# A change to a kernel

A Trainium2 kernel in Tile. Each change is traced through the code before it is run; then its result is given, and at the end why.

## The inputs

From the reference program:

~~~python
D_MODEL = 1024
BATCH = 1
SEQ = 256
DEPTH = 2
GRID_W = 64
CTX_LEN = 256
F32 = jnp.float32
HY_W = 384
HY_ORDER = 2
HY_SHORT = 3
HY_EMB = 33
HY_HID = 64
RET_HEADS = 6
RET_DH = 64
RET_W = RET_HEADS * RET_DH
RET_CHUNK = 64
ROPE_BASE = 10000.0
ML_HEADS = 4
ML_DH = 64
ML_W = ML_HEADS * ML_DH
ML_SHORT = 3
ML_CHUNK = 64
MIX_W = HY_W + RET_W + ML_W
N_BRANCH = 3
HY_OFF = 0
RET_OFF = HY_OFF + 3 * HY_W
ML_OFF = RET_OFF + 4 * RET_W
MLG_OFF = ML_OFF + 4 * ML_W
GATE_OFF = MLG_OFF + 4 * ML_HEADS
N_IN = GATE_OFF + N_BRANCH * D_MODEL
D_FF = ((8 * D_MODEL // 3 + 127) // 128) * 128
N_EXPERTS = 8
TOP_K = 2
N_DENSE = (DEPTH + 1) // 2
N_MOE = DEPTH // 2
EPS = 1e-6
kernel_name = 'hybrid_hyena_retnet_mlstm_moe_dit'
~~~

## The kernel

This version passes the check below. Parts that the changes do not touch are left out, as marked.

~~~python
import math
from collections import deque
from contextlib import ExitStack, contextmanager
import numpy as np
import concourse.bass as bass
import concourse.tile as tile
from concourse import mybir
from concourse._compat import with_exitstack
F32 = mybir.dt.float32
F32R = mybir.dt.float32r
BF16 = mybir.dt.bfloat16
I32 = mybir.dt.int32
# ... lines 13 to 19 left out
T = 256
# ... lines 21 to 34 left out
def m_rows():
    tiles = [g * Q + o + c0 + np.arange(P) for o in (0, 256) for c0 in (0, P) for g in range(4)]
    tiles += [g * Q + 512 + 64 * (g % 2) + np.arange(P) for g in range(4)]
    tiles += [np.concatenate([(g + 1) * Q + 512 + np.arange(64), g * Q + 640 + np.arange(64)]) for g in (0, 2)]
    return np.concatenate(tiles)
# ... lines 40 to 46 left out
    _off += KD * _w
IN_ELEMS = _off
IN_AT = {n: (w, o) for n, _, w, o in IN_CHUNKS}
BRANCHES = ((2, 768, 2), (0, 0, 3), (1, 384, 3))
MOD_PARTS = [(l, s) for l in range(2) for s in range(6) if l or s >= 2]
FF_CHUNKS = [(i * 384, 384) for i in range(7)] + [(2688, 128)]
COLS = {}
_off = 0
for _n, _w in (
    ("hv", 3), ("hx1", 3), ("hx2", 3), ("rq", 3), ("rk", 3), ("rg", 3), ("mq", 2), ("mk", 2), ("mo", 2),
    ("gate", 24), ("bmod", 48), ("gmix", 8), ("gffn", 8), ("hconv", 27), ("mconv", 12), ("skip", 6),
    ("fb1", 1), ("fb2", 1),
):
    COLS[_n] = (_off, _w)
    _off += _w
NCOL = _off
ROWS = {}
_off = 0
for _n, _w in (("rv", 384), ("mv", 256), ("mgb", 16), ("mgb2", 16), ("rdec", 12), ("hdec", 1536)):
    ROWS[_n] = (_off, _w)
    _off += _w
NROW = _off
def host_layout(inp):
    a = {k: np.asarray(v) for k, v in inp.items()}
    f = np.float32
    out = {}
    xt = np.concatenate([a["x"][0], a["ctx"][0]], 0).T
    out["xt"] = xt.reshape(KD, P, 2 * T).transpose(1, 0, 2)
    cc = np.stack([a["c"][0], a["c_ctx"]], 0)
    out["cc"] = cc.reshape(2, KD, P).transpose(2, 1, 0)
    def kblock(w, c0, n):
        k = w.shape[0] // P
        return w[:, c0:c0 + n].reshape(k, P, n).transpose(1, 0, 2).reshape(P, k * n)
    wm = a["w_mod"].reshape(2, KD, P, 6144).transpose(0, 2, 1, 3)
    out["wm0"] = np.stack([wm[0][:, :, s * 512:s * 512 + 512] for s in range(4)])
    out["wmod"] = np.stack([wm[l][:, :, s * 1024:s * 1024 + 1024] for l, s in MOD_PARTS])
    perm = [d * 8 + t * 4 + h for t in range(2) for d in range(2) for h in range(4)]
    win, wg, wout = [], [], []
    for l in range(2):
        parts = []
        for n, c0, w, _ in IN_CHUNKS:
            if n == "mv":
                w_mv = np.concatenate([a["w_in"][l][:, c0:c0 + 256], a["w_in"][l][:, 3712:3728][:, perm]], 1)
                blk = kblock(w_mv, 0, w)
            else:
                blk = kblock(a["w_in"][l], c0, w)
            parts.append(blk)
        win.append(np.concatenate(parts, 1))
        wg.append(np.concatenate([
            b for i, r0, kn in BRANCHES for j in range(4)
            for b in (kblock(a["w_in"][l], 3728 + i * 1024 + j * 256, 256),
                      kblock(a["w_up"][l][r0:r0 + kn * P], j * 256, 256))], 1))
        wout.append(np.concatenate([kblock(a["w_out"][l], j * 256, 256) for j in range(4)], 1))
    out["win"], out["wg"], out["wout"] = np.stack(win), np.stack(wg), np.stack(wout)
    def ff13(w1, w3, chunks):
        parts = []
        for c0, n in chunks:
            parts += [kblock(w1, c0, n), kblock(w3, c0, n)]
        return np.concatenate(parts, 1)
    out["ff13"] = ff13(a["ffn_w1"][0], a["ffn_w3"][0], FF_CHUNKS)
    w2 = a["ffn_w2"][0]
    out["ff2"] = np.concatenate(
        [kblock(w2[f0 * P:(f0 + fn) * P], j * 256, 256) for f0, fn in F_PARTS for j in range(4)], 1)
    steps = [np.concatenate([g * Q + o + np.arange(w) for g in range(4)]) for o, w in M_COLS]
    out["mo13"] = np.stack([np.concatenate([kblock(a[n][0, e][:, at], 0, len(at)) for at in steps for n in ("moe_w1", "moe_w3")], 1)
                            for e in range(NE)])
    rows = m_rows()
    out["mo2"] = np.stack([kblock(a["moe_w2"][0, e][rows], 0, D) for e in range(NE)])
    out["wr"] = kblock(a["moe_router"][0], 0, NE)
    cols, rows = [], []
    for l in range(2):
        b = a["b_in"][l]
        def col(v):
            return v.reshape(-1, P).T
        seg = {
            "hv": col(b[0:384]), "hx1": col(b[384:768]), "hx2": col(b[768:1152]),
            "rq": col(b[1152:1536]), "rk": col(b[1536:1920]), "rg": col(b[2304:2688]),
            "mq": col(b[2688:2944]), "mk": col(b[2944:3200]), "mo": col(b[3456:3712]),
            "gate": col(b[3728:]), "bmod": col(a["b_mod"][l]),
            "gmix": col(a["g_mix"][l]), "gffn": col(a["g_ffn"][l]),
# ... lines 127 to 133 stand in the diff
            b[1920:2304], b[3200:3456], b[3712:3728][perm],
            a["ml_gate_bias"][l].transpose(1, 0, 2).reshape(-1), a["ret_decay"][l].reshape(-1), a["hy_decay"][l]]))
    out["cols"], out["rows"] = np.stack(cols), np.stack(rows)
    out["f1"], out["f2"], out["f3"] = a["hy_f1"], a["hy_f2"], a["hy_f3"]
    out["tail"] = np.concatenate([a["g_final"], a["moe_router_b"][0]])
    b5 = np.zeros((P, 256), f)
    b5[0::32] = a["b_mod"][1][5120:].reshape(4, 256)
    out["b5"] = b5
    t = np.arange(T)
    k = np.arange(P)
    dft = []
    for odd in range(2):
        ang = np.pi * (((2 * k[None, :] + 1) * (2 * k[:, None] + odd)) % 1024) / 512.0
        dft += [np.cos(ang) / T, np.sin(ang) / T]
    ang = np.pi * (((2 * k[None, :] + 1) * (2 * k[:, None] + 1)) % 2048) / 1024.0
    cm, sm_, sg = np.cos(ang), np.sin(ang), np.where(k % 2, -1.0, 1.0)
    dft += [cm, sg[:, None] * sm_, sm_, sg[:, None] * cm]
    dft += [sm_ * sg[None, :], cm * sg[None, :]]
    out["dft"] = np.concatenate(dft, 1)
    pos = t.astype(f)
    bands = np.linspace(1e-4, 15, 16, dtype=f)
    z = (f(2.0 * np.pi) * pos / f(T))[:, None] * bands[None, :]
    tn = pos / f(T - 1)
    out["feats"] = np.concatenate([tn[:, None], np.cos(z), -np.sin(z)], -1).T
    inv = 1.0 / (10000.0 ** (np.arange(16) / 16.0))
    row, colid = t // 64, t % 64
    cos = np.zeros((64, T))
    sin = np.zeros((64, T))
    for half, ids in ((0, row), (1, colid)):
        g = ids[None, :] * inv[:, None]
        b0 = half * 32
        cos[b0:b0 + 16] = cos[b0 + 16:b0 + 32] = np.cos(g)
        sin[b0:b0 + 16] = -np.sin(g)
        sin[b0 + 16:b0 + 32] = np.sin(g)
    rope = np.concatenate([np.tile(cos, (2, 1)), np.tile(sin, (2, 1))], 1)
    p = np.arange(P)
    dl = np.arange(384)[None, :] - 128 - p[:, None]
    out["rtab"] = np.concatenate([rope, dl, np.maximum(dl, 0), np.broadcast_to(t + 1, (P, T))], 1)
    c = np.zeros((P, 8))
    for tt in range(2):
        c[:, tt] = 255 - (tt * P + p)
        c[:, 2 + tt] = tt * P + p
        c[:, 4 + tt] = -tn[tt::2]
    out["pcol"] = c
    eye = np.eye(P)
    rp = np.zeros((P, P))
    for m in range(P):
        q = m % 32
        rp[m - q + (q + 16) % 32, m] = 1.0
    le = (p[:, None] <= p[None, :]).astype(f)
    ge = (p[:, None] >= p[None, :]).astype(f)
    out["sq"] = np.stack([eye, rp, le, ge, NEG * (1 - le), NEG * (1 - ge), le - eye,
                          np.broadcast_to(p[None, :], (P, P))], 1)
    s8 = np.zeros((64, 8))
    for r in range(8):
        s8[32 * (r // 4) + r % 4, r] = 1.0
    out["sel"] = s8
    ms = np.zeros((P, 4))
    for g in range(4):
        ms[32 * g, g] = 1.0
    out["msel"] = ms
    return {k: np.ascontiguousarray(v, dtype=f) for k, v in out.items()}
N_MI = 10
FIRST = {'acp': 9, 'yp': 6, 'gtp': 4}
N_WMP = 2
SECOND = {'acp': 6, 'yp': 6, 'gtp': 2}
N_S5 = 5
N_K5 = 2
N_RO = 2
N_RA = 2
N_RM = 2
N_S3 = 6
N_R3 = 2
N_S2 = 3
N_WF2 = 3
N_WF = 5
N_WFY = 1
BANKS = {'mm': 3, 'pa': 2, 'pb': 2, 'pm': 1}
MERGE_BANKS = (('mm',), ('mm', 'pb'), ('mm', 'pa', 'pb'))
LATER = (1000, 1500, 1000, 2600, 2400, 2000, 2600, 2000, 200, 3200, 600)
FILTER_AT = 1
FFN_BANKS = ('mm', 'pb')
# ... lines 216 to 230 left out
def kernel_body(ctx: ExitStack, tc: tile.TileContext, A, out):
    nc = tc.nc
    V, S, G, PE = nc.vector, nc.scalar, nc.gpsimd, nc.tensor
    def dbg(name, ap):
        if DBG is not None and name in DBG:
            nc.sync.dma_start(DBG[name], ap)
    cst = ctx.enter_context(tc.tile_pool(name="cst", bufs=1))
    smp = ctx.enter_context(tc.tile_pool(name="smp", bufs=2))
# ... lines 239 to 245 left out
    def open_weights(st, wf=2, wh=2):
        PL["wf"] = st.enter_context(tc.tile_pool(name="wfp", bufs=wf))
        PL["wh"] = st.enter_context(tc.tile_pool(name="whp", bufs=wh))
        PL["ring"] = [("wf",), ("wh",)]
        return st
    def open_moe(st):
        for n in ("h0", "h1", "y"):
            PL[n] = st.enter_context(tc.tile_pool(name=f"ps_{n}", bufs=1, space=PSUM))
        PL["px"] = st.enter_context(tc.tile_pool(name="ps_px", bufs=2, space=PSUM))
# ... lines 255 to 258 left out
    def bank(tag, name):
        return PL[tag].tile([P, 512], F32, name=name, tag=tag)
    def mm_ps(name):
        mm_at[0] += 1
        return bank(PL["mms"][mm_at[0] % len(PL["mms"])], name)
    def px(name):
        return bank("px" if "px" in PL else "pa", name)
    def const(name, src, shape, eng=None):
        t = cst.tile(list(shape), F32, name=name, tag=name)
        (eng or nc.sync).dma_start(t, src)
# ... lines 269 to 277 left out
        at = tc.cur_priority
# ... lines 279 to 284 left out
    def raw_piece(src, n, name, ring=None, after=None):
        w = (ring or PL["wf"]).tile([P, PL["slot"]], F32, name=f"{name}_f", tag="wf")
        if after is not None:
            G.tensor_copy(w[0:1, 0:1], after[0:1, 0:1].bitcast(F32))
        nc.sync.dma_start(w[:, :n], src)
        return w[:, :n // 2], w[:, n // 2:n]
    def piece(src, n, name):
        fp, hp_ = (PL[r[count_of[0] % len(r)]] for r in PL["ring"])
        count_of[0] += 1
        w = fp.tile([P, PL["slot"]], F32, name=f"{name}_f", tag="wf")
        nc.sync.dma_start(w[:, :n], src)
        wh = hp_.tile([P, PL["slot"]], F32R, name=f"{name}_h", tag="wh")
        wl = hp_.tile([P, PL["slot"]], F32R, name=f"{name}_l", tag="wl")
# ... lines 298 to 307 left out
    def chunk(src, off, k, c, name, cuts=None):
# ... lines 309 to 311 left out
        for i, kn in enumerate(cuts):
            res.order += [(k, i) for k in range(len(res), len(res) + kn) for i in (0, 1)]
            res.order += [(k, 2) for k in range(len(res), len(res) + kn)]
            h, l = piece(src[:, off + len(res) * c: off + (len(res) + kn) * c], kn * c, f"{name}_{i}")
# ... lines 316 to 318 left out
    def two_parts(src, hi, lo):
        S.activation(hi, src, AF.Copy)
        V.tensor_sub(lo, src, hi.bitcast(F32))
# ... lines 322 to 324 left out
    def mm3(ps, ws, acts, js=slice(None)):
        for n, (k, i) in enumerate(ws.order):
            w, a = term(ws[k], acts[k], i)
            PE.matmul(ps, w[:, js], a, start=(n == 0), stop=(n == len(ws.order) - 1))
    def mmo(name, ws, acts, nj, nt, m=P):
# ... lines 330 to 336 left out
        for n, (k, i) in enumerate(ws.order):
# ... lines 338 to 343 left out
    cc = const("cc", A["cc"], [P, KD, 2])
    cols = [const("cols0", A["cols"][0], [P, NCOL]), None]
# ... lines 346 to 358 left out
    def C(l, n, i=0, w=1):
        return cols[l][:, COLS[n][0] + i: COLS[n][0] + i + w]
    def rsqrt(v, shape, name, post=1.0):
        y = smp.tile(shape, F32, name=f"{name}_y", tag=f"{name}_y")
        t = smp.tile(shape, F32, name=f"{name}_t", tag=f"{name}_t")
        hv = smp.tile(shape, F32, name=f"{name}_hv", tag=f"{name}_hv")
# ... lines 365 to 374 left out
    def log_sigmoid(x, shape, name):
        e = smp.tile(shape, F32, name=f"{name}_e", tag=f"{name}_e")
        s = smp.tile(shape, F32, name=f"{name}_s", tag=f"{name}_s")
        q = smp.tile(shape, F32, name=f"{name}_q", tag=f"{name}_q")
        r = smp.tile(shape, F32, name=f"{name}_r", tag=f"{name}_r")
# ... lines 380 to 394 left out
        modT.append(cst.tile([P, 48, 2], F32, name=f"modT{l}", tag=f"modT{l}"))
        a_mix.append(cst.tile([P, KD, 2], F32, name=f"amix{l}", tag=f"amix{l}"))
        a_ffn.append(cst.tile([P, KD, 2], F32, name=f"affn{l}", tag=f"affn{l}"))
    row5 = cst.tile([P, 256], F32, name="row5", tag="row5")
    def mod_gain(l, part, k0, n):
        for p_, gname, dst in ((1, "gmix", a_mix), (4, "gffn", a_ffn)):
            if p_ == part:
                V.scalar_tensor_tensor(dst[l][:, k0:k0 + n], modT[l][:, 8 * part + k0:8 * part + k0 + n], 1.0,
                                       C(l, gname, k0, n).unsqueeze(2).to_broadcast([P, n, 2]), op0=ALU.add, op1=ALU.mult)
    def mod_first(s, tiles):
        pm = bank("pm", f"mod0_{s}") if s % 2 else mm_ps(f"mod0_{s}")
        for k in range(KD):
            wt = tiles[k](f"wm0_{s}_{k}")
            nc.sync.dma_start(wt, A["wm0"][s, :, k])
            for g in range(4):
                PE.matmul(pm[32 * g:32 * g + 32, 0:P], sT[:, k], wt[:, g * P:g * P + P], start=(k == 0), stop=(k == KD - 1))
        rows = smp.tile([P, 256], F32, name=f"modrow{s}", tag="modrow")
        S.activation(rows[:, 0:P], pm[:, 0:P], AF.Copy)
        PE.transpose(pm[:, P:2 * P], rows[:, 0:P], ident)
        V.tensor_tensor(modT[0][:, 4 * s:4 * s + 4], pm[:, P:2 * P].rearrange("p (g r) -> p g r", g=4)[:, :, 0:2],
                        C(0, "bmod", 4 * s, 4).unsqueeze(2).to_broadcast([P, 4, 2]), op=ALU.add)
        mod_gain(0, s // 2, 4 * (s % 2), 4)
    def mod_part(l, part, ring=None, after=None, spare=()):
        pm, spare = None, list(spare)
        for k in range(KD):
            src, name = A["wmod"][MOD_PARTS.index((l, part)), :, k], f"wm{l}_{part}_{k}"
            if spare and spare[0] is None:
                spare.pop(0)
                w = raw_piece(src, 1024, name, ring)
            elif spare:
                w = [spare.pop(0)(f"{name}_{i}") for i in range(2)]
                for i in range(2):
                    nc.sync.dma_start(w[i], src[:, i * 512:i * 512 + 512])
            else:
                w = raw_piece(src, 1024, name, ring, after)
            pm = bank("pm", f"mod{l}_{part}") if pm is None else pm
# ... lines 431 to 433 left out
            if k < KD - 1:
                yield True
        rows = smp.tile([P, 256], F32, name=f"modrow{l}_{part}", tag="modrow")
        if (l, part) == (1, 5):
            nc.sync.dma_start(rows, A["b5"])
            V.tensor_tensor(row5, pm[:, 0:256], rows, op=ALU.add)
            return
        S.activation(rows, pm[:, 0:256], AF.Copy)
        for c in range(2):
            PE.transpose(pm[:, 256 + c * P:256 + c * P + P], rows[:, c * P:c * P + P], ident)
        V.tensor_tensor(modT[l][:, 8 * part:8 * part + 8].rearrange("p (g c) r -> p g c r", g=4),
                        pm[:, 256:512].rearrange("p (c g r) -> p g c r", c=2, g=4)[:, :, :, 0:2],
                        C(l, "bmod", 8 * part, 8).rearrange("p (g c) -> p g c", g=4)
                        .unsqueeze(3).to_broadcast([P, 4, 2, 2]), op=ALU.add)
        mod_gain(l, part, 0, 8)
        yield True
    layL, layR = ctx.enter_context(ExitStack()), ctx.enter_context(ExitStack())
    hlp = layL.enter_context(tc.tile_pool(name="hlp", bufs=16))
    mip = layL.enter_context(tc.tile_pool(name="mip", bufs=N_MI))
    layM = layL.enter_context(ExitStack())
    def open_merge(st, **n):
        for name, bufs in n.items():
            PL[name] = st.enter_context(tc.tile_pool(name=name, bufs=bufs))
    open_merge(layM, **FIRST)
    s5p = layR.enter_context(tc.tile_pool(name="s5p", bufs=N_S5, side="right"))
    tbp = layR.enter_context(tc.tile_pool(name="tbp", bufs=2, side="right"))
    lcp = layR.enter_context(tc.tile_pool(name="lcp", bufs=1, side="right"))
    def of(pool, tag, name, dt=F32):
        return pool.tile([P, 512], dt, name=name, tag=tag)
    def mi(name, dt=F32):
        return of(mip, "mi", name, dt)
    def ac(name, dt=F32):
        return of(PL["acp"], "acc", name, dt)
    def hl(name, dt=F32):
        return of(hlp, "hl", name, dt)
    def gt(name, dt=F32):
        return of(PL["gtp"], "gt", name, dt)
    def scratch(tag, w, bufs):
        def new(name, n=w, dt=F32):
            return s5p.tile([P, w], dt, name=name, tag=tag, bufs=bufs)[:, :n]
        return new
    s5 = scratch("s5", 512, N_S5)
    k5 = scratch("k5", 512, N_K5)
    ro = scratch("ro", 512, N_RO)
    ra = scratch("ra", 512, N_RA)
    rm = scratch("rm", 512, N_RM)
    s3 = scratch("s3", 384, N_S3)
    r3 = scratch("r3", 384, N_R3)
    s2 = scratch("s2", 256, N_S2)
    def several(new, name, n, W):
        res = []
        for i in range(n):
            if W == 512 or i % 2 == 0:
                t = new(f"{name}{i}")
            res.append(t[:, (i % 2) * 256:(i % 2) * 256 + 256] if W == 256 else t)
        return res
    sT = cst.tile([P, KD, 32], F32, name="sT", tag="sT")
    V.memset(sT, 0.0)
    tc_ = cst.tile([P, KD, 2], F32, name="tcc", tag="tcc")
    S.activation(tc_, cc, AF.Tanh, scale=0.5)
    V.tensor_scalar(tc_, tc_, 1.0, 0.5, op0=ALU.add, op1=ALU.mult)
    V.tensor_mul(sT[:, :, 0:2], tc_, cc)
    dft = lcp.tile([P, 10, P], F32, name="dft", tag="dft")
    F_AT, I_AT = ((4, 5), (6, 7)), ((4, 8), (6, 9))
    def back(t):
        return t[..., 127::-1]
    x0 = []
    def first_loads():
        nc.sync.dma_start(pcol, A["pcol"])
        for k in range(KD):
            x0.append(mi(f"x{k}"))
            nc.scalar.dma_start(x0[k], A["xt"][:, k])
        nc.sync.dma_start(sq, A["sq"][:, 0:4])
        V.tensor_copy(identb, ident)
    def more_constants():
        mk0 = s5("mk0")
        for t, src in ((mk0[:, 0:256], A["sq"][:, 4:6].rearrange("p a b -> p (a b)")),
                       (sel, A["sel"]), (wr, A["wr"].rearrange("p (k e) -> p k e", k=KD)), (msel, A["msel"]), (cols[1], A["cols"][1])):
            nc.sync.dma_start(t, src)
        V.tensor_copy(maskb, mk0[:, 0:256].rearrange("p (a b) -> p a b", a=2))
# ... lines 514 to 521 stand in the diff
        V.tensor_scalar(k, k, -12582912.0, None, op0=ALU.add)
        c1 = 6.28125
        c2 = TWO_PI - c1
        V.scalar_tensor_tensor(x, k, -c1, x, op0=ALU.mult, op1=ALU.add)
        V.scalar_tensor_tensor(x, k, -c2, x, op0=ALU.mult, op1=ALU.add)
        V.tensor_scalar(x, x, math.pi, -math.pi, op0=ALU.min, op1=ALU.max)
        S.activation(dst, x, AF.Sin)
# ... lines 529 to 537 stand in the diff
        PE.matmul(ph[:64, :T], f1, feats, start=True, stop=True)
# ... lines 539 to 565 stand in the diff
                if dr == 1 and tt == 0:
                    V.memset(w[0:1], 0.0)
                hh[dr, tt] = w
        for tt in range(2):
            pt = k5(f"fp{l}{o}{tt}", 384)
            G.tensor_add(pt, hh[0, tt], hh[1, tt])
            G.tensor_sub(hh[0, tt], hh[0, tt], hh[1, tt])
            pq.append((pt, hh[0, tt]))
        for kind in range(2):
            pk = []
            for odd in range(2):
                pk.append(bank("pa" if l else "pb", f"pk{l}{o}{kind}{odd}")[:, :384])
                PE.matmul(pk[odd], dft[:, 2 * odd + kind], pq[odd][kind], start=True, stop=True)
            ev_ = k5(f"kev{l}{o}{kind}", 384)
            S.activation(ev_, pk[0], AF.Copy)
            ev_, od_ = (v.rearrange("p (c f) -> p c f", c=3) for v in (ev_, pk[1]))
            V.tensor_add(kt[:, :, kind * 2], ev_, od_)
            if kind == 0:
                V.tensor_sub(kt[:, :, 1], ev_, od_)
            else:
                V.tensor_sub(kt[:, :, 3], od_, ev_)
        Ks[l, o] = kt
    def norm_scale(x, name):
        acc = s5(f"{name}acc")
        for k in range(KD):
            q = acc if k == 0 else s5(f"{name}sq{k}")
            S.activation(q, x[k], AF.Square)
            if 0 < k < KD - 1:
                V.tensor_add(acc, acc, q)
        for j, eng in enumerate((V, G)):
            sl = slice(j * T, j * T + T)
            eng.tensor_add(acc[:, sl], acc[:, sl], q[:, sl])
        pt = px(f"{name}ss")
        for tt in range(4):
            PE.matmul(pt[:, tt:tt + 1], acc[:, tt * P:(tt + 1) * P], ones[:, 0:1], start=True, stop=True)
        v = smp.tile([P, 4], F32, name=f"{name}v", tag="nv")
        V.tensor_scalar(v, pt[:, 0:4], 1.0 / D, EPS, op0=ALU.mult, op1=ALU.add)
        r = rsqrt(v, [P, 4], "n")
        pb = px(f"{name}rb")
        dg = s5(f"{name}dg")
        for tt in range(4):
            V.tensor_scalar(dg[:, tt * P:(tt + 1) * P], ident, r[:, tt:tt + 1], None, op0=ALU.mult)
            PE.matmul(pb[:, tt * P:(tt + 1) * P], ones, dg[:, tt * P:(tt + 1) * P], start=True, stop=True)
        rb = s5(f"{name}rbs")
        S.activation(rb, pb, AF.Copy)
        return rb, pb
    def norm_T(x, l, a, sh_part, name):
        rb, pb = rb0 if name == "n0" else norm_scale(x, name)
        hi, lo = [], []
        for k in range(KD):
            h = (s5 if name == "n0" else rm)(f"{name}h{k}")
            if name != "n0":
                a_, b_ = hl(f"{name}hi{k}", F32R), hl(f"{name}lo{k}", F32R)
                for j in range(2):
                    sl = slice(j * T, j * T + T)
                    bi = modT[l][:, sh_part * 8 + k, j:j + 1]
                    V.scalar_tensor_tensor(h[:, sl], x[k][:, sl], a[l][:, k, j:j + 1], (pb if k < FROM_PSUM else rb)[:, sl],
                                           op0=ALU.mult, op1=ALU.mult)
                    S.activation(a_[:, sl], h[:, sl], AF.Identity, bias=bi)
                    V.scalar_tensor_tensor(b_[:, sl], h[:, sl], bi, a_[:, sl].bitcast(F32), op0=ALU.add, op1=ALU.subtract)
                hi.append(a_)
                lo.append(b_)
                continue
            (G if k % 2 else V).tensor_mul(h, x[k], rb)
            for j in range(2):
                sl = slice(j * T, j * T + T)
                sc, bi = a[l][:, k, j:j + 1], modT[l][:, sh_part * 8 + k, j:j + 1]
                if j:
                    S.activation(h[:, sl], h[:, sl], AF.Identity, scale=sc, bias=bi)
                else:
                    V.tensor_scalar(h[:, sl], h[:, sl], sc, bi, op0=ALU.mult, op1=ALU.add)
            a_, b_ = two_parts(h, hl(f"{name}hi{k}", F32R), hl(f"{name}lo{k}", F32R))
            hi.append(a_)
            lo.append(b_)
        return hi, lo
    def on_act(dst, src):
        S.activation(dst, src, AF.Copy)
    XC = [{"S": on_act, "V": V.tensor_copy, "G": G.tensor_copy}[c] for c in XC_ON]
    layV, vp = ctx.enter_context(ExitStack()), None
    def layer(l, x, mixed=None, merged=None, done=None, behind=None):
# ... lines 646 to 662 left out
        vp = layV.enter_context(tc.tile_pool(name=f"vp{l}", bufs=1, side="right"))
        rows = vp.tile([P, ROWS["hdec"][0]], F32, name=f"rows{l}", tag="rows")
        nc.sync.dma_start(rows, A["rows"][l:l + 1, 0:ROWS["hdec"][0]].to_broadcast([P, ROWS["hdec"][0]]))
        def R(n):
            return rows[:, ROWS[n][0]: ROWS[n][0] + ROWS[n][1]]
        def pieces(n):
            w, off = IN_AT[n]
            return chunk(A["win"][l], off, KD, w, f"w{l}{n}")
        def product(name, ws, acts, nt, evac, m=P, ordered=False):
            nj = max(1, ws[0][0].shape[1] // P)
            if nt == 512 and not ordered:
                for j in range(nj):
                    ps = mm_ps(f"{name}{j}")
                    mm3(ps, ws, acts, slice(j * P, j * P + m))
                    evac(j, ps)
            else:
                for j, ps in enumerate(mmo(name, ws, acts, nj, nt, m)):
# ... lines 680 to 684 left out
        def proj_tok(n, evac):
# ... lines 686 to 688 left out
            banks = [mm_ps(f"u{l}{n}{b}") if b < 3 else bank("pa" if n == "mv" else "pb", f"u{l}{n}{b}") for b in range(4 // per)]
            outs = [banks[tt // per][:, (tt % per) * w:(tt % per) * w + w] for tt in range(4)]
            for m, (k, i) in enumerate(ws.order):
# ... lines 692 to 698 left out
        def conv(j, ps, cname, wname, widx, ntile, dst, nt, sc=None):
            ns = nt // T
            raw = s5p.tile([P, 2, 258], F32, name=f"raw{l}{cname}{j}", tag="raw", bufs=1)
            G.memset(raw[:, 0:ns, 0:258:257], 0.0)
            S.activation(raw[:, 0:ns, 1:257], ps[:, :nt].rearrange("p (s t) -> p s t", s=ns), AF.Identity,
                         bias=C(l, cname, j))
            o = dst[:, :nt].rearrange("p (s t) -> p s t", s=ns)
            def wc(i):
                return C(l, wname, i * ntile + widx) if sc is None else sc[:, i * ntile + widx:i * ntile + widx + 1]
# ... lines 708 to 712 left out
        def y_cut(k, src):
# ... lines 714 to 717 left out
            y[k] = two_parts(src[:, :W], *hi_lo)
# ... lines 719 to 739 left out
        for i in range(3):
            V.tensor_scalar(mcw[:, i * 4:i * 4 + 2], C(l, "mconv", i * 4, 2), 0.5, None, op0=ALU.mult)
            V.tensor_scalar(mcw[:, i * 4 + 2:i * 4 + 4], C(l, "mconv", i * 4 + 2, 2), 0.0625, None, op0=ALU.mult)
# ... lines 743 to 757 left out
        V.tensor_scalar(o5, C(l, "mo", 0, 2), 0.5, None, op0=ALU.mult)
# ... lines 759 to 768 left out
        pB = bank("pa", f"ml{l}B")
# ... lines 770 to 781 left out
        par = bank("pa", f"ml{l}ar")
        for tt in range(4):
# ... lines 784 to 790 left out
        pBL = bank("pa", f"ml{l}BL")
        for i, tt in enumerate((2, 3)):
# ... lines 793 to 795 left out
        for p0, c0 in ((0, 511), (32, T)):
            sl = slice(p0, p0 + 32)
# ... lines 798 to 803 left out
        pgl = bank("pa", f"ml{l}gl")
# ... lines 805 to 807 left out
        pgc = bank("pa", f"ml{l}gc")
        for tt in range(4):
# ... lines 810 to 824 left out
        for s in seqs:
            src = gr[:, s * T:s * T + T].unsqueeze(1).to_broadcast([64, 2, T])
            gx[s] = [gt(f"gx{l}{s}{i}", F32R)[:64] for i in range(2)]
            two_parts(src, *(t.rearrange("p (a t) -> p a t", a=2) for t in gx[s]))
# ... lines 829 to 837 left out
        def finish():
            stats(hsum.rearrange("p (g e) -> p g e", e=64), 8, f"ml{l}", 0.5)
            pt = bank("pa", f"ml{l}ot{items[0][0]}")
            for i, (s, j) in enumerate(items):
# ... lines 842 to 844 left out
            for i, (s, j) in enumerate(items):
                sl = slice(s * T, s * T + T)
                V.scalar_tensor_tensor(mo[j][:, sl], mo[j][:, sl], 1.0, pt[:, i * 256:i * 256 + 256], op0=ALU.add, op1=ALU.mult)
            items.clear()
        for j in range(2):
            nm = f"ml{l}{j}"
            ptk = bank("pa", f"{nm}kt")
            for tt in range(2):
                PE.transpose(ptk[:, tt * P:(tt + 1) * P], mk[j][:, T + tt * P:T + (tt + 1) * P], ident)
            kds = k5(f"{nm}kds")
# ... lines 855 to 859 left out
            pC = bank("pa", f"{nm}C")
# ... lines 861 to 864 left out
            cb = s3(f"{nm}Cb")
# ... lines 866 to 870 left out
            for s in seqs:
                ws = {}
                for h in range(2):
                    pS = bank("pa", f"{nm}s{s}{h}")
                    for b, (st_, tt) in enumerate(blocks):
# ... lines 876 to 878 left out
                    for dr in range(2):
                        hd = 2 * j + h
                        r = dr * 4 + hd
                        pW = bank("pa", f"{nm}w{s}{h}{dr}")
# ... lines 883 to 887 left out
                        w = s3(f"{nm}W{s}{h}{dr}")
# ... lines 889 to 894 left out
                for dr in range(2):
                    pn = bank("pa", f"{nm}n{s}{dr}")
                    for tt in range(2):
                        for h in range(2):
                            use = [b for b in range(3) if blocks[b + dr][1] == tt]
                            for i, b in enumerate(use):
                                PE.matmul(pn[:, (tt * 2 + h) * 65:(tt * 2 + h) * 65 + 65], ws[dr, h][:, b * P:(b + 1) * P],
                                          mv[:, 2 * s + blocks[b + dr][0], 2 * j + h], start=(i == 0), stop=(i == len(use) - 1))
                    nb_ = s3(f"{nm}nb{s}{dr}")
                    nv = nb_[:, :260].rearrange("p (t h e) -> p t h e", t=2, h=2)
                    if s == 0:
                        pi = bank("pa", f"{nm}i{dr}")
# ... lines 907 to 919 left out
                    ho = s2(f"{nm}ho{s}{dr}")
# ... lines 921 to 938 left out
        for which, n in enumerate(("hv", "hx1", "hx2")):
            proj(n, hy_evac(which))
        def hyena():
            groups = [[(0, c), (1, c)] for c in range(3)] if both else [[(0, 0), (0, 1)], [(0, 2)]]
            for g, blocks in enumerate(groups):
# ... lines 944 to 946 left out
                for o in range(2):
# ... lines 948 to 958 left out
                    pt = bank("pb", f"{nm}t")
# ... lines 960 to 967 left out
                    for kind in range(2):
                        pf = bank("pb", f"{nm}f{kind}")
# ... lines 970 to 987 left out
                    py = bank("pb", f"{nm}y")
# ... lines 989 to 994 left out
                    if both:
                        zov, sk = zo.rearrange("p (b n) -> p b n", b=2), C(l, "skip", o * 3 + c0)
# ... lines 997 to 1001 left out
                    else:
                        for b, (s, c) in enumerate(blocks):
                            zob, sk = zo[:, b * T:(b + 1) * T], C(l, "skip", o * 3 + c)
# ... lines 1005 to 1014 left out
        V.tensor_scalar(q8, C(l, "rq", 0, 3), 0.125, None, op0=ALU.mult)
        rg5 = smp.tile([P, 3], F32, name=f"rg5{l}", tag="rg5")
        V.tensor_scalar(rg5, C(l, "rg", 0, 3), 0.5, None, op0=ALU.mult)
# ... lines 1018 to 1022 left out
        def rk_evac(j, ps):
            S.activation(rk[j], ps, AF.Identity, bias=C(l, "rk", j))
        def rg_evac(j, ps):
            S.activation(rg[j][:, :W], ps[:, :W], AF.Tanh, scale=0.5, bias=rg5[:, j:j + 1])
            V.tensor_scalar(rg[j][:, :W], rg[j][:, :W], 1.0, None, op0=ALU.add)
            V.scalar_tensor_tensor(rg[j][:, :W], ps[:, :W], C(l, "rg", j), rg[j][:, :W], op0=ALU.add, op1=ALU.mult)
# ... lines 1029 to 1036 left out
        nc.sync.dma_start(rtab, A["rtab"])
# ... lines 1038 to 1040 left out
        for dr in range(2):
# ... lines 1042 to 1052 left out
        def retention():
            og, items = None, []
            def finish():
                n = len(items) * 256
                stats(og[:, :n].rearrange("p (g e) -> p g e", e=64), n // 64, f"ret{l}", 0.5)
                pt = bank("pa", f"ret{l}ot{items[0][0]}{items[0][1]}")
                for c0 in range(0, n, P):
                    PE.transpose(pt[:, c0:c0 + P], og[:, c0:c0 + P], ident)
                for i, (s, j) in enumerate(items):
                    sl = slice(s * T, s * T + T)
# ... lines 1063 to 1066 left out
            for j in range(3):
                nm = f"ret{l}{j}"
                for nme, t in (("q", rq[j]), ("k", rk[j])):
                    pr = bank("pa", f"{nm}r{nme}")
                    PE.matmul(pr[:, :T], rperm, t[:, :T], start=True, stop=True)
                    tm = s2(f"{nm}rt{nme}")
# ... lines 1073 to 1075 left out
                ptk = bank("pa", f"{nm}kt")
                for tt in range(2):
                    PE.transpose(ptk[:, tt * P:(tt + 1) * P], rk[j][:, T + tt * P:T + (tt + 1) * P], ident)
                kds = k5(f"{nm}kds")
# ... lines 1080 to 1083 left out
                pS = bank("pa", f"{nm}S")
# ... lines 1085 to 1088 left out
                sb = s2(f"{nm}Sb")
                G.memset(sb[:, :256], 0.0)
                sbv = sb[:, :256].rearrange("p (d e) -> p d e", d=2)
# ... lines 1092 to 1109 left out
                for s in seqs:
                    at = []
                    pas = [bank("pa", f"{nm}a{h}{s}") for h in range(2)]
                    for i, stile in enumerate((1, 0)):
# ... lines 1114 to 1117 left out
                    for h in range(2):
                        pa = pas[h]
                        a_ = ra(f"{nm}A{h}{s}")
                        V.tensor_tensor(a_[:, 0:T], pa[:, 0:T], Ms[h][:, 0:T], op=ALU.mult)
                        V.tensor_tensor(a_[:, T:512], pa[:, T:512], Ms[h][:, P:P + T], op=ALU.mult)
                        at.append(a_)
                    po = bank("pa", f"{nm}o{s}")
                    for tt in range(2):
                        ts = slice(tt * P, tt * P + P)
# ... lines 1127 to 1129 left out
                        for h in range(2):
                            mms += [(slice(tt * P + h * 64, tt * P + h * 64 + 64), at[h][:, i * T + tt * P:i * T + tt * P + P],
                                     rv[:, 2 * s + stile, (2 * j + h) * 64:(2 * j + h) * 64 + 64]) for i, stile in enumerate((1, 0))]
                        for i, (cs, a_, b_) in enumerate(mms):
# ... lines 1134 to 1148 left out
        V.tensor_scalar(gb5, C(l, "gate", 0, 24), 0.5, None, op0=ALU.mult)
# ... lines 1150 to 1152 left out
        for bi, (i, r0, kn) in enumerate(BRANCHES):
# ... lines 1154 to 1156 left out
            for jp in range(4):
                w = chunk(A["wg"][l], off, KD + kn, 256, f"wg{l}{i}{jp}", cuts=(4, 4, kn))
# ... lines 1159 to 1172 left out
        if both:
            x = []
            for k in range(KD):
                xk = mi(f"xr{k}")
                nc.sync.dma_start(xk, A["xt"][:, k])
                x.append(xk)
# ... lines 1179 to 1182 left out
        for jp in range(4):
            wo = chunk(A["wout"][l], jp * 2048, KD, 256, f"wout{l}{jp}", cuts=(4, 4))
            PL["last"] = wo[-1][0]
            def o_evac(j2, ps):
                j = jp * 2 + j2
                for s in range(W // T):
                    sl = slice(s * T, s * T + T)
# ... lines 1190 to 1195 left out
    def dense_ffn(x, then):
# ... lines 1197 to 1200 left out
        for pi, (f0, fn) in enumerate(F_PARTS):
            hh = []
            for ci in range(8):
# ... lines 1204 to 1212 left out
                for wi in range(2):
                    w = chunk(A["ff13"], 2 * KD * c0 + wi * KD * n, KD, n, f"fw{wi}{ci}")
# ... lines 1215 to 1224 left out
                    if ci == 0 and wi == 0:
                        for j, ps in enumerate(mmo("ff00", w, list(zip(hi, lo)), 3, 512)):
                            f_evac(j, ps)
                    else:
                        for j in range(n // P):
                            js = slice(j * P, (j + 1) * P)
# ... lines 1231 to 1235 left out
            for jp in range(4):
                w2 = chunk(A["ff2"], off2, fn, 256, f"fw2{f0}{jp}")
                off2 += fn * 256
                for j2, ps in enumerate(mmo(f"f2{f0}{jp}", w2, hh, 2, 512)):
                    j = jp * 2 + j2
                    for s in range(2):
                        sl = slice(s * T, s * T + T)
# ... lines 1243 to 1250 left out
    def router_weights():
        sq2 = sm.tile([P, 2, P], F32, name="sq2", tag="sq2")
        nc.gpsimd.dma_start(sq2, A["sq"][:, 6:8])
# ... lines 1254 to 1257 left out
        nc.gpsimd.dma_start(rb, A["tail"][None, D:D + NE].to_broadcast([P, NE]))
        row = sm.tile([2, 512], F32, name="row", tag="row")
        nc.gpsimd.dma_start(row, A["tail"][0:D].rearrange("(h c) -> h c", h=2))
        wra = sm.tile([P, KD, NE], F32, name="wra", tag="wra")
        V.tensor_tensor(wra, wr, a_ffn[1][:, :, 0:1].to_broadcast([P, KD, NE]), op=ALU.mult)
        pl2 = bank("pa", "plog")
# ... lines 1264 to 1268 left out
    def router_tile(k):
        if k == 0:
            router.update(plg=bank("pm", "plg"), pss=bank("pb", "mss"), q=[], xt={}, xn={})
# ... lines 1272 to 1283 left out
        for tt in range(2):
            PE.matmul(plg[:, tt * NE:(tt + 1) * NE], x[:, k % 2 * T + tt * P:k % 2 * T + tt * P + P], router["wra"][:, k],
                      start=(k == 0 and tt == 0), stop=(k == KD - 1 and tt == 1), skip_group_check=True)
        if k % 4 == 3:
            for tt in range(2):
                hf = k // 4
                pt = bank("pa", f"xt{tt}{hf}")
# ... lines 1291 to 1305 left out
    def moe(x):
# ... lines 1307 to 1322 left out
        def expert_rows(name, own):
            return A[name][bass.ds(own, 1)].rearrange("o p f -> (o p) f") if not isinstance(own, int) else A[name][own]
        def raw(src, n, name):
            if early:
                return early.popleft()
            w = PL[raws[count_of[0] % len(raws)]].tile([P, 2048], F32, name=name, tag="wf")
            count_of[0] += 1
            nc.sync.dma_start(w[:, :n], src)
# ... lines 1331 to 1334 left out
        def st(n, shape=(P, 2, NE)):
            return sm.tile(list(shape), F32, name=n, tag=n)
# ... lines 1337 to 1339 left out
        for tt in range(2):
# ... lines 1341 to 1382 left out
        with later(LATER[8]):
# ... lines 1384 to 1397 left out
            def placed(dst, src, n):
                V.tensor_tensor(prod[:, :n], big.unsqueeze(1).to_broadcast([P, n, NE, NE]),
                                src.unsqueeze(2).to_broadcast([P, n, NE, NE]), op=ALU.mult)
                V.tensor_reduce(dst, prod[:, :n], axis=AX.X, op=ALU.add)
# ... lines 1402 to 1473 left out
        def ep(name, tag, bufs, n=512, dt=F32):
# ... lines 1475 to 1495 left out
        def fetch(nm, e, nu):
# ... lines 1497 to 1507 left out
            for hf in range(2):
# ... lines 1509 to 1512 left out
                for i in range(4):
                    k, at = hf * 4 + i, slice(i * CAP, (i + 1) * CAP)
# ... lines 1515 to 1551 left out
        def scatter_last(nm, nu, pT, y, m5q):
# ... lines 1553 to 1560 left out
            for n, part in enumerate((yh, yl)):
                for tt in range(2):
                    for u in range(nu):
                        for g in range(4):
                            rows, at = slice(32 * g, 32 * g + 32), (g % 2) * 512 + tt * 256
                            PE.matmul(po[g // 2][:, at:at + 256], pT[rows, (2 * u + tt) * P:(2 * u + tt + 1) * P],
                                      part[rows, u * 256:u * 256 + 256], start=(n == 0 and u == 0 and tt == 0),
# ... lines 1568 to 1573 left out
        def gather(nm, e, nu, pos_, msk):
# ... lines 1575 to 1577 left out
            for n, (tt, part) in enumerate((tt, part) for tt in range(2) for part in range(3)):
# ... lines 1579 to 1583 left out
            for hf in range(2):
                pg = px(f"g{nm}{hf}")
                for i in range(4):
                    for n, (tt, part) in enumerate((tt, part) for tt in range(2) for part in range(3)):
# ... lines 1588 to 1615 left out
        def turn(nm, j, t, hT, NU):
# ... lines 1617 to 1627 left out
            else:
                v = lambda x, two: x[:, 0:4 * CAP].rearrange("p (u h two s) -> p two u h s", u=NU, h=2, two=2)[:, two]
                tail = hT[:, 20 * CAP:22 * CAP].rearrange("p (u h s) -> p u h s", u=NU, h=2)
                for c in range(2):
# ... lines 1632 to 1634 left out
                    hf = slice(64 * c, 64 * c + 64)
# ... lines 1636 to 1650 left out
        def hidden(nm, e, nu, gs):
            hT, off, own = ep(f"hT{nm}", "hT", 1, DFF * CAP // P), 0, expert_at(e)
            for j, (_, c) in enumerate(M_COLS):
# ... lines 1654 to 1686 left out
        def scatter(nm, e, NU, pT, y, last):
# ... lines 1688 to 1690 left out
            for g in range(4):
                for u in range(NU):
                    rows, at = slice(32 * u, 32 * u + 32), slice(g * 256, (g + 1) * 256)
                    src = y[32 * g:32 * g + 32, u * 256:u * 256 + 256]
                    S.activation(yh[rows, at], src, AF.Copy)
                    V.tensor_tensor(yl[rows, at], src, yh[rows, at].bitcast(F32), op=ALU.subtract)
# ... lines 1697 to 1699 left out
                for tt in range(2):
                    po = px(f"sc{nm}{hf}{tt}")
                    for i, part in enumerate((yh, yl)):
# ... lines 1703 to 1719 left out
        def finish(new):
# ... lines 1721 to 1724 left out
            for eng, tt, hf in ((V, 0, 0), (G, 1, 0), (V, 1, 1)):
                zg[tt, hf] = new(f"zg{tt}{hf}")
# ... lines 1727 to 1731 left out
            for tt in range(2):
                for hf in range(2):
                    sc = r[:, tt:tt + 1]
                    if (tt, hf) == (0, 1):
                        o = new("zg01")
# ... lines 1737 to 1808 left out
    tiles = [[lambda n: of(PL["acp"], "acc", n)] * 8, [lambda n: of(PL["yp"], "y", n)] * 4 + [gt] * 4]
# ... lines 1810 to 1813 left out
    for i, s in enumerate((0, 2, 1, 3)):
# ... lines 1815 to 1817 left out
        if i == 0:
            nc.sync.dma_start(dft, A["dft"].rearrange("p (a m) -> p a m", m=P))
# ... lines 1820 to 1838 left out
    def prefetch(tag, n, after=None):
        for i in range(len(ahead), len(ahead) + n):
            w = PL[tag].tile([P, 2048], F32, name=f"early{i}", tag="wf")
            if after is not None:
                G.tensor_copy(w[0:1, 0:1], after[0:1, 0:1].bitcast(F32))
            nc.sync.dma_start(w, A["mo13"][0][:, i * 2048:(i + 1) * 2048])
# ... lines 1845 to 1882 left out
def kernel(**inputs):
# ... lines 1884 to 1887 left out
    aps = {n: nc.dram_tensor(f"in_{n}_dram", a.shape, F32, kind="ExternalInput").ap() for n, a in arrays.items()}
# ... lines 1889 to 1892 left out
~~~

## The check

Each version is built for the chip and then run in the instruction-level simulator with its race detector on. The run must end, and the outputs must be finite and agree with the reference within bounds. A version can fail by a data race, a semaphore race, a deadlock, NaN or inf, wrong values, a read of memory that it has not written, or a refusal by the build. The simulator fills memory that was never written with NaN and refuses most reads of bytes that still belong to an earlier tile. Tile gives a tile its slot at its first write; tiles of one tag take their slots in the order in which the code first writes them, while other ready work may be reordered; a deadlock over slots is found when the kernel is built. The race detector takes semaphore waits and drains, with what follows from them, as order. Queue order serves between TensorE's matmuls and transposes, except in the row-tile case below; on another engine it does not order a compute instruction's write after an earlier compute instruction's read, whatever the distance. It also counts as data races, when nothing orders them, two engines on one PSUM bank and 32-partition quadrant, reads included; two matmuls from different row tiles of one tiling mode into one bank and quadrant; and two Pool instructions in which different Q7 cores both read or both write the same 16 partitions, the cores being counted from each operand's start partition. A wait on an engine's compute instruction covers its earlier compute instructions. Most reads of SBUF or PSUM bytes last written under another tensor's name are refused, padding included.

## Change 1, to the kernel above

~~~diff
--- before.py
+++ after.py
@@ -127,7 +127,7 @@
             "hconv": col(a["hy_conv"][l].reshape(-1)), "mconv": col(a["ml_conv"][l].reshape(-1)),
             "skip": col(a["hy_skip"][l].reshape(-1)),
             "fb1": np.concatenate([a["hy_fb1"][l], np.zeros(64, f)])[:, None],
-            "fb2": np.concatenate([a["hy_fb2"][l], np.zeros(64, f)])[:, None],
+            "fb2": np.concatenate([a["hy_fb2"][l], a["hy_fb2"][l]])[:, None],
         }
         cols.append(np.concatenate([seg[n] for n in COLS], 1))
         rows.append(np.concatenate([
@@ -514,8 +514,8 @@
         V.tensor_scalar(nsel, sel, -1.0, None, op0=ALU.mult)
         yield from ()
     def sin_of(dst, src, bias, name):
-        xk = k5(f"{name}x")
-        x, k = xk[:64, :T], xk[:64, T:]
+        xk, n = k5(f"{name}x"), dst.shape[0]
+        x, k = xk[:n, :T], xk[:n, T:]
         V.tensor_scalar(x, src, bias, None, op0=ALU.add)
         V.tensor_scalar(k, x, 1.0 / TWO_PI, None, op0=ALU.mult)
         V.tensor_scalar(k, k, 12582912.0, None, op0=ALU.add)
@@ -529,9 +529,9 @@
     h2s = {}
     def filter_inner(l):
         f12 = s2(f"f12_{l}")
-        f1, f2 = f12[:33, :64], f12[:64, 64:128]
+        f1, f2 = f12[:33, :64], f12[:64, 64:192]
         feats = s2(f"feats{l}")[:33, :T]
-        for t, src in ((f1, A["f1"][l]), (f2, A["f2"][l]), (feats, A["feats"])):
+        for t, src in ((f1, A["f1"][l]), (f2[:, :64], A["f2"][l]), (f2[:, 64:], A["f2"][l]), (feats, A["feats"])):
             nc.sync.dma_start(t, src)
         yield True
         ph = bank("pa" if l else "pb", f"hid1_{l}")
@@ -539,27 +539,28 @@
         h1 = s2(f"h1_{l}")[:64, :T]
         sin_of(h1, ph[:64, :T], C(l, "fb1")[:64], f"sa{l}")
         ph = bank("pa" if l else "pb", f"hid2_{l}")
-        PE.matmul(ph[:64, :T], f2, h1, start=True, stop=True)
-        h2s[l] = s2(f"h2_{l}")[:64, :T]
-        sin_of(h2s[l], ph[:64, :T], C(l, "fb2")[:64], f"sb{l}")
+        PE.matmul(ph[:, :T], f2, h1, start=True, stop=True)
+        h2s[l] = s2(f"h2_{l}")[:, :T]
+        sin_of(h2s[l], ph[:, :T], C(l, "fb2"), f"sb{l}")
     Ks = {}
     def filter_bank(l, o):
         kt = tbp.tile([P, 1536], F32, name=f"K{l}{o}", tag="K").rearrange("p (c i f) -> p c i f", c=3, i=4)
         hh, pq, loads = {}, [], []
         new = (lambda name: hl(name)[:, :384]) if l == 0 else r3
+        f = new(f"f3_{l}{o}")
         for dr in range(2):
             wa = new(f"wabs{l}{o}{dr}")
             c0 = ROWS["hdec"][0] + (2 * o + dr) * 384
             nc.sync.dma_start(wa, A["rows"][l:l + 1, c0:c0 + 384].to_broadcast([P, 384]))
-            f = new(f"f3_{l}{o}{dr}")
-            nc.sync.dma_start(f[:64], A["f3"][l, :, (2 * o + dr) * 384:(2 * o + dr + 1) * 384])
-            loads.append((wa, f))
+            nc.sync.dma_start(f[64 * dr:64 * dr + 64], A["f3"][l, :, (2 * o + dr) * 384:(2 * o + dr + 1) * 384])
+            loads.append(wa)
         yield True
-        for dr, (wa, f) in enumerate(loads):
+        for wa in loads:
             S.activation(wa, wa, AF.Abs)
-            for tt in range(2):
-                ph = bank("pa" if l else "pb", f"fh{l}{o}{dr}{tt}")
-                PE.matmul(ph[:, :384], h2s[l].rearrange("p (t two) -> p two t", two=2)[:, tt], f[:64], start=True, stop=True)
+        for tt in range(2):
+            for dr, wa in enumerate(loads):
+                ph, rows = bank("pa" if l else "pb", f"fh{l}{o}{dr}{tt}"), slice(64 * dr, 64 * dr + 64)
+                PE.matmul(ph[:, :384], h2s[l][rows].rearrange("p (t two) -> p two t", two=2)[:, tt], f[rows], start=True, stop=True)
                 w = s3(f"win{l}{o}{dr}{tt}")
                 S.activation(w, wa, AF.Exp, scale=pcol[:, 4 + tt:5 + tt])
                 V.tensor_mul(w, w, ph[:, :384])
~~~

### Trace

1. The hunks, in order.
- H1: the host column `fb2` holds `hy_fb2` twice (rows 0-63 and 64-127) in place of zeros; its width stays 1, so `NCOL` is unchanged.
- H2: `sin_of` slices its `k5` tile to `n = dst.shape[0]` partitions in place of 64.
- H3: `f2` widens to `f12[:64, 64:192]` in an `s2` tile and is loaded by two DMAs.
- H4: the `hid2` matmul writes `ph[:, :T]` (128 partitions, tag `pa` or `pb`); `h2s[l]` and its sine cover 128 partitions.
- H5: `filter_bank` takes one tile `f` before the `dr` loop; direction `dr` is loaded at partitions `64*dr`. The tag is `hl` for l=0 and `r3` for l=1.
- H6: both `Abs` come first; the loops become `tt` outer, `dr` inner; the matmul operands come from partitions `rows`. Tags `pa`/`pb` and `s3` are touched.

2. H1 and H2. `seg["fb2"]` is 64+64 = 128 rows by 1 column. For `sa`, `dst` is `h1` with n=64, and `src` `ph[:64, :T]` and bias `[:64]` match. For `sb`, n=128: `x = xk[:128, :256]`, `k = xk[:128, 256:]` in a 512-wide tile. `x` is written by the first `tensor_scalar` and `k` by the second, each before any read. The two SBUF inputs `k` and `x` of `scalar_tensor_tensor` both start at partition 0.

3. H3 and H4. Is `f2` inside the tile and wholly written? `s2` is 256 wide; columns 64:128 and 128:192 each receive `A["f2"][l]`, 64×64, on partitions 0-63. `f1` lies in columns 0:64, so the three DMAs are disjoint. The matmul has K=64, M=128, N=256, which is 1 KiB in one bank, with `start=True`. Output partition 64+m equals output partition m, and the bias repeats, so `h2s[l][64:128]` equals `h2s[l][0:64]`. All 128 partitions of `ph[:, :256]` are written before `sin_of` reads them. The number of `s2` allocations is unchanged.

4. H5, writes. `f[0:64]` gets columns `(2o)*384` onward and `f[64:128]` gets `(2o+1)*384` onward; for o=1, dr=1 this is 1152:1536, within the 4×384 columns. Both halves are written under the name `f3_{l}{o}` before the matmuls read them.

5. H5 and H6, slots for l=1, where `new` is `r3` with `bufs=N_R3`, and `N_R3 = 2`. In the passing code the tiles were wa0, f0, wa1, f1. wa0 and f0 took the two slots. Their last readers were the two `Exp` and two matmuls of dr=0, which needed neither wa1 nor f1. Both slots were then released and wa1, f1 followed. Four tiles passed through two slots as two pairs.

6. The new code has three `r3` tiles per call. First writes in code order: wa0 (DMA, dr=0), then `f` (`f[0:64]`, dr=0), then wa1 (DMA, dr=1). If slots went by `tile()` order it would be f, wa0, wa1, with the same first two holders. With both slots free at best, wa0 and `f` take them, and wa1 needs one released. Can either be released without wa1?

7. The last reader of `f` is the matmul tt=1, dr=1, and the last reader of wa0 is `Exp` tt=1, dr=0, which writes `win110`-type tile (o, dr=0, tt=1) of tag `s3`. The `s3` tiles in the new code order are w(dr0,tt0), w(dr1,tt0), w(dr0,tt1), w(dr1,tt1). Each is first written by `S.activation(w, wa, AF.Exp, ...)`. Tiles of one tag are first written in the order the code writes them, so w(dr0,tt1) cannot be written before w(dr1,tt0). That write reads wa1. Thus the release of wa0 needs `Exp`(dr0,tt1), which follows `Exp`(dr1,tt0), which needs wa1 loaded. `N_S3 = 6` leaves room for four tiles, but the order binds regardless of room. wa0 cannot free a slot for wa1.

8. The other way out is the release of `f`. It needs all four matmuls, each into a fresh `pa` tile, and `BANKS['pa']` is 2. In code order: ph(0,0) takes one bank and ph(dr1,tt0) the second. ph(0,0) is released after `V.tensor_mul(w, w, ph[:, :384])` on w(dr0,tt0), which needs only wa0, so ph(dr0,tt1) gets that bank. ph(dr1,tt1) needs a further release. ph(dr1,tt0) is read by the multiply on w(dr1,tt0), which needs wa1. ph(dr0,tt1) is read by the multiply on w(dr0,tt1), which by step 7 also waits for wa1. Both banks stay held, the fourth matmul gets no bank, and `f` is never released.

9. The cycle is therefore closed on both slots: wa1's load waits for wa0 or `f`; wa0 waits for `Exp`(dr1,tt0), which reads wa1; `f` waits for a `pa` bank whose readers wait for wa1. The lines that open the PSUM pools and call `filter_bank` are left out. The printed lines give the bank counts, the l=1 branch (`else r3`, `"pa" if l`) and `N_R3 = 2`, which the diff does not alter.

10. Layer 0. `new` draws from `hl` with 16 slots, and the call now needs three tiles where it took four. All three must be live together, where a pair sufficed before; how many `hl` slots are free at the call depends on lines left out. With `pb` at 2 banks and all three loaded, ph(dr1,tt1) gets the bank of ph(dr1,tt0) after its multiply.

11. Row tiles in H6. For dr=1 both operands start at partition 64 (`h2s[l][rows]`, `f[rows]`), K=64, M=128 (stride 2 over 256 columns), and the output starts at partition 0. The Trainium skill, "PSUM — Partial Sum Buffer", states that different row tiles must not write one bank at the same time. Neighbouring matmuls dr0 and dr1 write different live tiles, hence different banks. A bank reused by the other row tile is first read by the VectorE multiply, and the new matmul waits for that release, which orders the two writes.

12. Values. `pcol[:, 4 + tt]` still pairs with token parity `tt`, `V.memset(w[0:1], 0.0)` still keys on dr=1, tt=0, and `hh[dr, tt]` is filled for all four pairs. Each `Abs` follows its own load.

13. Weighing. Shapes, operands, coverage and values close in steps 2-4, 11 and 12, so no illegal operand or unwritten read is found. The slot cycle of steps 6-9 in `filter_bank(1, o)` does not depend on timing: three tiles must be live in a tag of two slots, and neither holder can be released first. A deadlock over slots is found when the kernel is built, ahead of anything the simulator could report. The forecast is a deadlock found at the build.

Verdict before the run: it deadlocks (chance of passing: 6 in 100).

### Result

The version deadlocked.

~~~text
DeadlockException: Deadlock detected!
Tile raw1mq1_8115 (needed by I-8116, InstMemset from kernel.py::703) is waiting for a slot of tag 'raw' of pool 's5p' (bufs=1); all of that tag's slots are held by raw1mq0_8106.
Tile wabs101_5202 (needed by I-5203, InstDMACopy from kernel.py::554) is waiting for a slot of tag 'r3' of pool 's5p' (bufs=2); all of that tag's slots are held by f3_10_5198, wabs100_5199.
Tile w1mv_2_h_7921 (needed by I-7923, InstActivation from kernel.py::320) is waiting for a slot of tag 'wh' of pool 'whp' (bufs=2); all of that tag's slots are held by w1mv_0_h_7909, w1mv_1_h_7915.
Tile xc4_7889 (needed by I-7895, InstTensorCopy from kernel.py::661) is waiting for a slot of tag 'mi' of pool 'mip' (bufs=10); all of that tag's slots are held by xc0_7887, xc2_7888, xr0_4330, xr1_4332, xr2_4334, xr3_4336, xr4_4338, xr5_4340, xr6_4342, xr7_4344.
Tile w1mq_1_f_8050 (needed by I-8051, InstDMACopy from kernel.py::295) is waiting for a slot of tag 'wf' of pool 'wfp' (bufs=2); all of that tag's slots are held by w1mq_0_f_8044, w1mv_2_f_7919.
Tile fh1011_5223 (needed by I-5224, InstMatmult from kernel.py::563) is waiting for a slot of tag 'pa' of pool 'ps_pa' (bufs=2); all of that tag's slots are held by fh1001_5218, fh1010_5212.
If the tiles on a line above must be live at the same time, raise bufs= for their tag or give some of them another tag.
  line 1891, in kernel: build(nc, aps, out)
  line 1882, in build: with tile.TileContext(nc, schedule_with_timeline_sim=True) as tc:
~~~

## Trying a fix

Steps 6-9 found it: `wabs101` waits on `r3` (bufs=2), held by `f3_10` and `wabs100`; `fh1011` waits on `pa`, held by `fh1001` and `fh1010`. A repair can let `wabs100` go before `wabs101`; creating the windows direction by direction needs no third slot.

~~~diff
--- before.py
+++ after.py
@@ -556,12 +556,15 @@
             loads.append(wa)
         yield True
-        for wa in loads:
+        wins = {}
+        for dr, wa in enumerate(loads):
             S.activation(wa, wa, AF.Abs)
+            for tt in range(2):
+                wins[dr, tt] = s3(f"win{l}{o}{dr}{tt}")
+                S.activation(wins[dr, tt], wa, AF.Exp, scale=pcol[:, 4 + tt:5 + tt])
         for tt in range(2):
-            for dr, wa in enumerate(loads):
+            for dr in range(2):
                 ph, rows = bank("pa" if l else "pb", f"fh{l}{o}{dr}{tt}"), slice(64 * dr, 64 * dr + 64)
                 PE.matmul(ph[:, :384], h2s[l][rows].rearrange("p (t two) -> p two t", two=2)[:, tt], f[rows], start=True, stop=True)
-                w = s3(f"win{l}{o}{dr}{tt}")
-                S.activation(w, wa, AF.Exp, scale=pcol[:, 4 + tt:5 + tt])
+                w = wins[dr, tt]
                 V.tensor_mul(w, w, ph[:, :384])
                 if dr == 1 and tt == 0:
~~~

Both `Exp` of direction 0 now precede any window of direction 1, so `wabs100` is released and `wabs101` takes its slot while `f` stays. The four `s3` windows were already live together, within six slots, and no space is added. The stacked operands and alternating row tiles remain. The remaining risk is a fault hidden behind the deadlock, such as a row-tile race or an order in left-out lines; it seems small. Chance of passing: 88 in 100.

The patched version passed the check.

The run confirms that the patched version builds and passes the check; it was not run on a chip. The patch cures the fault: the stacked operands, `tt` outer for the matmuls and the alternating row tiles stay. For l=1, the load of the second `wa` waits for both `Exp` of the first; in the passing kernel that load also had to wait for a released slot. Its one window hunk was tested together with the rest of change 1. The release of `wabs100` is needed only while `f` and both `wa` tiles share the two slots of `r3` and `f` stays: a third slot would let `wabs101` load without the release of `wabs100`, but that was not tried, and whether the space allows it depends on lines left out.

## Why change 1 failed

The check's description gives the rule: tiles of one tag are first written in code order. The message does not name the edge this adds between the `s3` windows, yet that edge keeps the first `wa` tile from being released.

The passing kernel also had `N_R3 = 2`. There `dr` was the outer loop, so the first pair (`wa`, `f`) could finish without the second, whose loads then took the released slots.

On a chip. The build stops while the instructions are being ordered, so no program exists and nothing reaches a chip.

The trace in hindsight. Steps 6 to 9 decided it, and the message confirms the holders that they predicted. One name in step 7 is false: "`win110`-type tile"; `win{l}{o}{dr}{tt}` with l=1, o=0, dr=0, tt=1 ends in 1001. The argument does not depend on it.

Step 9 rested on left-out lines for the PSUM pools and the calls; the message prints `pa` with bufs=2. Step 4 took the width of `f3` from unprinted shapes. Step 10 left the free `hl` slots open: the message lists no tile waiting for `hl`, and the patched version builds with the same three `hl` tiles per call, though its new order no longer needs all three live together. It keeps the row-tiled matmuls of step 11, which settles those for the simulator, not for the chip.

To carry over. When a change merges tiles or swaps loop order so that a shared tile lives across all trips, recount how many tiles of each tag must be live together, in every branch that picks the tag, against its `bufs`. If the count is over, test whether any holder's last reader can run without the waiting tile; creating the results in another order may let one holder go first.
